# A change to a kernel

A Trainium2 kernel in raw Bass. Each change is traced through the code before it is run; then its result is given, and at the end why.

## The inputs

From the reference program:

~~~python
D_MODEL = 1024
BATCH = 1
SEQ = 256
DEPTH = 1
MIX_WIDTH = D_MODEL
RWKV_WIDTH = MIX_WIDTH // 2
POOL_WIDTH = MIX_WIDTH - RWKV_WIDTH
HEAD_SIZE = 64
N_HEADS = RWKV_WIDTH // HEAD_SIZE
D_DECAY_LORA = max(32, int(round(1.8 * RWKV_WIDTH ** 0.5 / 32)) * 32)
D_AAA_LORA = max(32, int(round(1.8 * RWKV_WIDTH ** 0.5 / 32)) * 32)
D_GATE_LORA = max(32, int(round(0.6 * RWKV_WIDTH ** 0.8 / 32)) * 32)
POOL_WINDOWS = (2, 4, 8, 16)
N_POOL_GROUPS = len(POOL_WINDOWS)
POOL_GROUP = POOL_WIDTH // N_POOL_GROUPS
D_FF = 256 * ((8 * D_MODEL // 3 + 255) // 256)
SPLIT_SIZES = (RWKV_WIDTH, RWKV_WIDTH, RWKV_WIDTH, D_DECAY_LORA, D_AAA_LORA, D_GATE_LORA, POOL_WIDTH)
RWKV_COLS = sum(SPLIT_SIZES[:6])
IN_COLS = sum(SPLIT_SIZES)
RMS_EPS = 1e-6
GN_EPS = 64e-5
L2_EPS = 1e-12
MIX_WIDTH_2 = D_MODEL
HEAD_DIM = 64
SWA_Q_HEADS = 8
SWA_KV_HEADS = 2
SWA_GROUP = SWA_Q_HEADS // SWA_KV_HEADS
WINDOW = 128
BLOCK = 128
DIFF_HEADS = 4
DIFF_VDIM = 2 * HEAD_DIM
Q_BLOCK = 128
def setup_inputs(seed=0):
    out = dict(first_inputs(seed))
    for name, value in second_inputs(seed + 1).items():
        if name != "x":
            out[name + "_2"] = value
    return out
def setup_inputs(seed=0):
    import zlib
    import numpy as np
    out = dict(_drawn_inputs(seed))
    spreads = {}
    factors = {'w_lora_up': 5.965,
     'a0': 3.165,
     'ln_b': 2.758,
     'g_mix_2': 3.094,
     'sinks_2': 8.0,
     'g_diff_2': 5.406,
     'g_cross_2': 8.0,
     'g_mem_2': 8.0,
     'g_mlp_2': 9.703,
     'g_final_2': 7.953}
    for name, (base, spread) in spreads.items():
        noise = np.random.default_rng([zlib.crc32(name.encode()), seed]).standard_normal(out[name].shape)
        drawn = base * np.exp(spread * noise) if base else spread * noise
        out[name] = __import__('jax').numpy.asarray(drawn.astype(out[name].dtype))
    for name, factor in factors.items():
        out[name] = (out[name] * factor).astype(out[name].dtype)
    return out
~~~

## The kernel

This version passes the check below. Parts that the changes do not touch are left out, as marked.

~~~python
import math
from contextlib import ExitStack
import numpy as np
import concourse.bass as bass
from concourse import mybir
F32 = mybir.dt.float32
F32R = mybir.dt.float32r
I32 = mybir.dt.int32
ALU = mybir.AluOpType
ACT = mybir.ActivationFunctionType
AX_X = mybir.AxisListType.X
P = 128
D = 1024
T = 256
NT = T // P
KC = D // P
RW = 512
NF = RW // P
FF = 2816
FC = FF // P
# ... lines 21 to 26 left out
RMS_EPS = 1e-6
NORM_EPS = 1e-5
# ... lines 29 to 34 left out
RAW = 3
RING = 6
LEAD = 4
B_FFN1 = 0
B_WIN = B_FFN1 + 3 * FC
N_WIN = 18
B_WOUT = B_WIN + N_WIN
B_FFN2 = B_WOUT + KC
B_CKV = B_FFN2 + 3 * FC
N_CKV = 2 * KC
B_WIN2 = B_CKV + N_CKV
N_WIN2 = 18
B_WOUT2 = B_WIN2 + N_WIN2
B_CQ = B_WOUT2 + KC
B_CO = B_CQ + KC
B_MLP = B_CO + KC
N_UNITS = B_MLP + 2 * FC2
WIN_COLS = [LORA, LORA + P] + [x for f in range(NF) for x in (RW + f * P, f * P)] + \
           [POOL + g * P for g in range(NF)] + [2 * RW + f * P for f in range(NF)]
VEC_ROWS = {}
_at = 0
for _name, _n in (("ffn1_norm", 8), ("mix_norm", 8), ("ffn2_norm", 8), ("g_mix_2", 8), ("g_cross_2", 8),
                  ("g_mem_2", 8), ("g_mlp_2", 8), ("w0", 4), ("a0", 4), ("k_k", 4), ("k_a", 4), ("r_k", 4),
                  ("ln_w", 4), ("ln_b", 4), ("pool_scale", 4), ("mu_shift", 13), ("mu_tail", 1), ("g_diff_2", 1)):
    VEC_ROWS[_name] = _at
    _at += _n
# ... lines 61 to 72 stand in the diff
        a, n = CONST_COLS[name]
        c[:, a:a + n] = value
    i, j = np.arange(P)[:, None], np.arange(P)[None, :]
    put("ident", i == j)
# ... lines 77 to 82 left out
    for k in range(7):
# ... lines 84 to 86 left out
        if k == 0:
            put("lev0", upper.T)
    put("prev", np.where(j > i, 0.0, NEG))
    put("diag", np.where(j <= i, 0.0, NEG))
    t1 = np.arange(1, PAD + 1)
# ... lines 92 to 97 stand in the diff
    with ctx:
        def sb(name, shape, dt=F32):
# ... lines 100 to 103 left out
        X = sb("X", [P, NT, D])
        XT = sb("XT", [P, KC, 2 * T], F32R)
        H = sb("H", [P, 3, 2 * T], F32R)
        CON = sb("CON", [P, N_CONST])
        VEC = sb("VEC", [P, P])
# ... lines 109 to 111 left out
        SMALL = sb("SMALL", [P, 512])
        AN = 24 * 1024
        arena = sb("arena", [P, AN])
        PS = [ctx.enter_context(nc.psum_tensor(f"ps{i}", [P, 512], F32)) for i in range(8)]
        def ar(off, *shape):
            n = int(np.prod(shape))
            assert off + n <= AN, (off, shape)
            v = arena[:, off:off + n]
            if len(shape) == 2:
                v = v.rearrange("p (a b) -> p a b", a=shape[0])
            return v
        def con(name, rows=P):
            a, n = CONST_COLS[name]
            return CON[0:rows, a:a + n]
        def vec(name, i=0):
# ... lines 127 to 139 stand in the diff
        KTOK = ar(1024 * 3 + 512, RW)
        RB = ar(1024 * 8, 4, T)
# ... lines 142 to 154 left out
        LBUF = ar(EX, 2, T)
# ... lines 156 to 190 left out
        CSC = ar(2048, 4, 512)
        CPT = ar(4096, 4, 512)
# ... lines 193 to 205 stand in the diff
            sems("g_low g_sum silu u_low u_sum h_val h_hi h_ready")
        r_low, r_sum, r_hi, r_ready = \
            sems("r_low r_sum r_hi r_ready")
        w_zero, w_low, w_sum, w_mix, lora_act, lora_mm, sw_done, sa_done = \
            sems("w_zero w_low w_sum w_mix lora_act lora_mm sw_done sa_done")
        sg_done, sq_ready, ssq_mm, nrm_done, ec_ready, dec_done, kk_ready, bp_ready = \
            sems("sg_done sq_ready ssq_mm nrm_done ec_ready dec_done kk_ready bp_ready")
        bp_mm, bon_done, tok_mm, tok_ev = \
            sems("bp_mm bon_done tok_mm tok_ev")
        m_mm, m_ev, levmask, t_mm, t_ev, inv_mm, inv_ev, s_r_mm = \
            sems("m_mm m_ev levmask t_mm t_ev inv_mm inv_ev s_r_mm")
        s_r_ev, s_u_mm, s_u_ev, s_y_mm, s_y_ev, s_s_mm, s_s_ev = \
            sems("s_r_ev s_u_mm s_u_ev s_y_mm s_y_ev s_s_mm s_s_ev")
# ... lines 219 to 226 left out
        pt_ev, pv_mm, o_hi, od_ss, od_ms, od_std, od_norm, odt_mm = \
            sems("pt_ev pv_mm o_hi od_ss od_ms od_std od_norm odt_mm")
        c_low, c_sum, ct_mm, ct_ev = \
            sems("c_low c_sum ct_mm ct_ev")
        own_dve, = sems("own_dve")
# ... lines 232 to 235 left out
        class Count:
            def __init__(self):
                self.n = 0
# ... lines 239 to 244 stand in the diff
                ("diff", 1, [0, 2]), ("diff", 1, [1, 3]), ("diff", 1, [4, 6]), ("diff", 1, [5, 7]),
                ("diff", 0, [0, 2, 4, 6]), ("diff", 0, [1, 3, 5, 7])]
# ... lines 247 to 252 left out
        def _(sp):
            def load(n, dn, src):
                if n >= RAW:
                    sp.wait_ge(lo_ready, n - RAW + 1 + dn)
                dst = raw[:, n % RAW, :]
                if len(src.shape) == 3:
                    dst = dst.rearrange("p (c n) -> p c n", c=src.shape[1])
                sp.dma_start(dst, src).then_inc(raw_full[n % RAW], 16)
            def cols(name, lo=None):
                v = t[name][0].rearrange("(c p) n -> p c n", p=P)
# ... lines 263 to 285 stand in the diff
            sp.dma_start(LWG[0:32, :], t["g_lora_up"][0, 64:96, :]).then_inc(small_in, 16)
            sp.dma_start(WPL[:, :, :], t["w_pool"][0].rearrange("g c d -> c g d")).then_inc(small_in, 16)
            def load_ffn(b, pre, first):
# ... lines 289 to 292 left out
                with sp.Fori(0, 10) as i:
                    for k in range(2):
                        for m in range(3):
                            q = 3 * k + m
                            if m == 0:
                                src = cols(u)[:, :, bass.ds(i * (2 * P) + (k + 1) * P, P)]
                            elif m == 1:
                                src = rows(d)[:, bass.ds(i * 2 + k, 1), :]
                            else:
                                src = cols(g)[:, :, bass.ds(i * (2 * P) + (k + 2) * P, P)]
# ... lines 303 to 306 left out
            load_ffn(B_FFN1, "ffn1", True)
            for i, c in enumerate(WIN_COLS):
                load(B_WIN + i, 0, cols("w_in", c))
# ... lines 310 to 316 stand in the diff
            sp.dma_start(POSI.bitcast(I32), t["positions_2"].broadcast_to([P, T])).then_inc(pos_in, 16)
            for k, name in enumerate(("lambda_q1_2", "lambda_k1_2", "lambda_q2_2", "lambda_k2_2")):
                sp.dma_start(LAMV[:, k, :], t[name].broadcast_to([P, 64])).then_inc(pos_in, 16)
            sp.dma_start(SNK, t["sinks_2"].broadcast_to([P, 8])).then_inc(pos_in, 16)
# ... lines 321 to 331 left out
            up, down = cols("w_up_2"), rows("w_down_2")
            with sp.Fori(0, 10) as i:
                for k in range(3):
                    load(B_MLP + 1 + 2 * k, i * 6, up[:, :, bass.ds(i * (3 * P) + (k + 1) * P, P)])
                    load(B_MLP + 2 + 2 * k, i * 6, down[:, bass.ds(i * 3 + k, 1), :])
# ... lines 337 to 356 stand in the diff
                last.then_inc(unit_used, 1)
            def b_unit(n, dn, act, start=False, stop=False):
                pe.wait_ge(lo_ready, n + 1 + dn)
                s = n % RING
                for tt in range(NT):
                    hi = act[:, tt * P:(tt + 1) * P]
                    lo = act[:, T + tt * P:T + (tt + 1) * P]
# ... lines 364 to 400 stand in the diff
                    fs = slice(f * P, (f + 1) * P)
# ... lines 402 to 406 left out
                    mm(PS[6][:, T:2 * T], LWA[:, 1, fs], LW[0:64, :]).then_inc(lora_mm, 1)
                    mm(PS[7][:, 0:T], LWG[:, fs], LG[:, :]).then_inc(lora_mm, 1)
                def head_sums(src, ready, done):
                    pe.wait_ge(ready, 1)
                    for k in range(2):
                        mm(PS[6 + k][:, :], con("blk"), src[:, 2 * k:2 * k + 2, :]).then_inc(done, 1)
                pe.wait_ge(small_in, 16 * 5)
                pe.wait_ge(w_zero, 6)
# ... lines 415 to 421 stand in the diff
                        pe.wait_ge(sg_done, NF)
# ... lines 423 to 534 left out
            def attention():
                norm_t("mem")
                def turn_value(i):
# ... lines 538 to 541 left out
                    for tt in range(NT):
                        last = pe.transpose(PS[6 + i % 2][:, tt * P:(tt + 1) * P], CTM[:, i % 2, tt * P:(tt + 1) * P],
                                            ident)
                    last.then_inc(ct_mm, 1)
# ... lines 546 to 552 stand in the diff
                pe.wait_ge(ct_ev, KC)
                norm_t("mix2")
                n_rope = n_vt = 0
                for i in range(N_WIN2 + 1):
# ... lines 557 to 563 stand in the diff
                    pe.wait_ge(q_sum, k + 1)
# ... lines 565 to 571 left out
                    else:
                        if n_rope:
                            pe.wait_ge(rope_done, n_rope)
                        mm(PS[6][:, 0:T], con("swap32"), QKV[:, k, :]).then_inc(rope_mm, 1)
                        n_rope += 1
# ... lines 577 to 583 stand in the diff
                    nk = (n + 1) * P
                    for m, h in enumerate(maps):
                        hp = slice(64 * (h % 2), 64 * (h % 2) + 64)
# ... lines 587 to 635 left out
                for c in range(KC):
                    pe.wait_ge(yt_ready, KC + max(4, c + 1))
                    b_unit(B_WOUT2 + c, 0, XT[:, c, :], start=(c == 0), stop=(c == KC - 1))
            def cross():
                norm_t("cross")
# ... lines 641 to 648 stand in the diff
                        h = 2 * (j % 2) + m
                        pe.wait_ge(c_sum, N_CKV + 2 * h + 2)
                        for k in range(2):
                            last = mm(PS[j][:, m * T:(m + 1) * T], CQ[:, 2 * h + k, n * P:(n + 1) * P],
# ... lines 653 to 664 left out
                for h in range(4):
                    pe.wait_ge(pt_ev, 9 + h + 1)
                    for d in range(2):
                        for kb in range(2):
                            last = mm(PS[h][:, d * T:(d + 1) * T], CVT[:, kb, h * 2 * P + d * P:h * 2 * P + (d + 1) * P],
                                      CPT[:, h, kb * T:(kb + 1) * T], start=(kb == 0), stop=(kb == 1))
                    last.then_inc(pv_mm, 1)
                pe.wait_ge(yt_ready, 2 * KC + KC)
# ... lines 673 to 690 stand in the diff
                down(2, 6)
                with pe.Fori(0, 9) as i:
                    for k in range(3):
                        up(4 + k, 7 + 2 * k, i * 6, i * 3)
                        down(3 + k, 8 + 2 * k, i * 6, i * 3)
                up(31, 61)
# ... lines 697 to 717 stand in the diff
            def split_hi(n, i=None):
                c = 16 * (n // RAW + 1)
                act.wait_ge(raw_full[n % RAW], c if i is None else i * (16 * RING // RAW) + c)
                if n >= RING:
                    act.wait_ge(unit_used, n - RING + 1 if i is None else i * RING + (n - RING + 1))
                act.activation(whi[:, n % RING, :], raw[:, n % RAW, :], ACT.Copy).then_inc(hi_ready, 1)
            splits = Count()
            def split_to(n):
# ... lines 726 to 738 stand in the diff
                    act.wait_ge(tp, 4 * q + b + 1)
                    for c in (2 * b, 2 * b + 1):
                        ins = act.activation(XT[:, c, 0:T], PS[4 + b][:, (c % 2) * T:(c % 2 + 1) * T], ACT.Copy,
                            scale=vec(gain, c))
                        if c % 2:
                            ins.then_inc(xt_hi, 1)
            def ffn(b, f):
                J = FC * f
                def chunk(j, i=None):
                    dj, dn = (0, 0) if i is None else (i * 2, i * 6)
# ... lines 749 to 789 left out
            def mix():
# ... lines 791 to 848 left out
                for k in range(2):
                    act.wait_ge(gn_var, k + 1)
                    act.activation(GV[:, 2 * k:2 * k + 2, :], GV[:, 2 * k:2 * k + 2, :],
                        ACT.Sqrt).then_inc(gn_std, 1)
# ... lines 853 to 855 left out
                for c in range(KC):
# ... lines 857 to 871 stand in the diff
                    value(i)
                norm_hi("mix2", "g_mix_2")
# ... lines 874 to 920 left out
                for h in range(4):
                    act.wait_ge(odt_mm, h // 2 + 1)
                    ins = act.activation(XT[:, 4 + h, 0:T], PS[4 + h // 2][:, (h % 2) * T:(h % 2 + 1) * T], ACT.Copy,
                        scale=GD8)
# ... lines 925 to 928 left out
            def value(i):
                k = i - KC
                act.wait_ge(ct_mm, k + 1)
# ... lines 932 to 939 stand in the diff
                split_to(B_CO + RING)
# ... lines 941 to 958 left out
            def mlp():
                def chunk(j, i=None):
                    dj, dn = (0, 0) if i is None else (i * 3, i * 6)
# ... lines 962 to 971 left out
                    act.wait_ge(h_val, 2 * FC + j + 1 + dj)
                    if j >= 3:
                        act.wait_ge(unit_used, B_MLP + 2 * (j - 3) + 2 + 1 + dn)
# ... lines 975 to 978 left out
                with act.Fori(0, 9) as i:
                    for k in range(3):
# ... lines 981 to 1009 stand in the diff
            add, sub, mul, mx, mn = ALU.add, ALU.subtract, ALU.mult, ALU.max, ALU.min
            def split_lo(n, i=None):
                dve.wait_ge(hi_ready, n + 1 if i is None else i * RING + (n + 1))
                if n >= RING:
                    dve.wait_ge(unit_used, n - RING + 1 if i is None else i * RING + (n - RING + 1))
                dve.tensor_tensor(wlo[:, n % RING, :], raw[:, n % RAW, :], whi[:, n % RING, :].bitcast(F32),
                    sub).then_inc(lo_ready, 1)
            splits = Count()
            def split_to(n):
# ... lines 1019 to 1039 stand in the diff
                    return dve.tensor_tensor(XT[:, c, T:2 * T], ps, hi, sub)
                return dve.scalar_tensor_tensor(XT[:, c, T:2 * T], ps, scale, hi, mul, sub)
            def norm_lo(name, gain):
                q = NTP[name]
                for b in range(4):
                    dve.wait_ge(xt_hi, 4 * q + b + 1)
# ... lines 1046 to 1060 stand in the diff
                    dj = 0 if i is None else i * 2
                    q = j % 2
# ... lines 1063 to 1069 left out
                    dve.wait_ge(g_low, J + j + 1 + dj)
                    dve.tensor_tensor(GS[:, q, :], PS[4 + q][:, 0:T], GL[:, q, :], add).then_inc(g_sum, 1)
# ... lines 1072 to 1075 left out
                    dve.wait_ge(u_sum, J + j + 1 + dj)
                    dve.wait_ge(silu, J + j + 1 + dj)
                    dve.tensor_tensor(HS[:, q, :], SG[:, q, :], US[:, q, :], mul).then_inc(h_val, 1)
                    dve.wait_ge(h_val, J + j + 1 + dj)
                    dve.wait_ge(h_hi, J + j + 1 + dj)
                    dve.tensor_tensor(H[:, q, T:2 * T], HS[:, q, :], H[:, q, 0:T].bitcast(F32),
                        sub).then_inc(h_ready, 1)
# ... lines 1083 to 1085 left out
                with dve.Fori(0, 9) as i:
                    for k in range(2):
# ... lines 1088 to 1094 stand in the diff
                    n = B_WIN + i
                    split_to(n + LEAD + 1)
                    dve.wait_ge(w_low, i + 1)
                    ps, low = PS[4 + i % 2][:, 0:T], WLOW[:, i % 2, :]
                    if 10 <= i < 14:
                        dve.tensor_tensor(PP[:, i - 10, PAD:], ps, low, add).then_inc(w_sum, 1)
                    else:
                        dst = LBUF[:, i, :] if i < 2 else PV[:, i - 14, :] if i >= 14 else \
# ... lines 1103 to 1137 left out
                            ins = dve.scalar_tensor_tensor(DP[:, f, :], PR[:, f, :], vec("r_k", f), K2[:, f, :], mul,
                                mul)
# ... lines 1140 to 1241 left out
                for k in range(2):
# ... lines 1243 to 1249 left out
                    for f in (2 * k, 2 * k + 1):
                        dve.tensor_scalar(YO[:, f, :], YO[:, f, :], vec("ln_w", f), vec("ln_b", f), mul,
                            add).then_inc(own_dve, own.next())
                    dve.wait_ge(own_dve, own.n)
                    dve.tensor_tensor(YO[:, fs, :], YO[:, fs, :], BON[:, fs, :], add).then_inc(own_dve,
# ... lines 1255 to 1258 left out
                for f in range(NF):
                    dve.wait_ge(y_hi, f + 1)
# ... lines 1261 to 1267 stand in the diff
                dve.wait_ge(pos_in, 16 * 6)
                dve.tensor_copy(POSF, POSI.bitcast(I32)).then_inc(own_dve, own.next())
                dve.wait_ge(own_dve, own.n)
                dve.tensor_scalar(ANG, POSF, con("freq"), None, mul).then_inc(own_dve, own.next())
                dve.wait_ge(own_dve, own.n)
                for k, turn in ((0, 0.25), (1, 0.0)):
                    dve.tensor_scalar(RA[k], ANG, 1.0 / (2 * math.pi), turn, mul, add).then_inc(own_dve,
                        own.next())
                    dve.wait_ge(own_dve, own.n)
                    dve.tensor_scalar(RA[k], RA[k], big, -big, add, add).then_inc(own_dve, own.next())
                    dve.wait_ge(own_dve, own.n)
                    dve.scalar_tensor_tensor(RA[2 + k], RA[k], -C1, ANG, mul, add).then_inc(own_dve, own.next())
# ... lines 1280 to 1288 left out
                dve.tensor_scalar(RA[1], RA[1], con("sign"), None, mul).then_inc(rope_arg, 1)
                for k in range(2):
# ... lines 1291 to 1297 left out
                    else:
# ... lines 1299 to 1308 stand in the diff
                    k = i - KC
                    if k >= 2:
                        dve.wait_ge(ct_mm, k - 1)
# ... lines 1312 to 1318 stand in the diff
                dve.wait_ge(lam_arg, 1)
                n_rope = 0
                for i in range(N_WIN2 + 1):
                    if i < N_WIN2:
                        split_to(B_WIN2 + i + LEAD + 1)
                        dve.wait_ge(q_low, i + 1)
                        dve.tensor_tensor(QKV[:, i, :], PS[4 + i % 2][:, 0:T], CLOW[:, i % 2, :],
                            add).then_inc(q_sum, 1)
# ... lines 1327 to 1431 left out
                for h in range(4):
                    dve.wait_ge(o_hi, 2 + h // 2 + 1)
# ... lines 1434 to 1442 stand in the diff
                    dve.wait_ge(c_low, N_CKV + i + 1)
                    dve.tensor_tensor(CQ[:, i, :], PS[4 + i % 2][:, 0:T], CLOW[:, i % 2, :],
                        add).then_inc(c_sum, 1)
# ... lines 1446 to 1471 left out
                for h in range(4):
                    dve.wait_ge(o_hi, 4 + h + 1)
                    for d in range(2):
# ... lines 1475 to 1481 stand in the diff
                    q = j % 3
                    for k in range(2):
                        if k:
                            dve.wait_ge(r_low, j + 1 + dj)
                            dve.tensor_tensor(US[:, q, :], PS[4 + q][:, 0:T], UL[:, q, :], add).then_inc(r_sum, 1)
# ... lines 1487 to 1489 left out
                    dve.wait_ge(r_sum, j + 1 + dj)
                    dve.scalar_tensor_tensor(HS[:, q, :], US[:, q, :], 0.0, US[:, q, :], mx, mul).then_inc(h_val, 1)
                    dve.wait_ge(h_val, 2 * FC + j + 1 + dj)
                    dve.wait_ge(r_hi, j + 1 + dj)
# ... lines 1494 to 1498 left out
                with dve.Fori(0, 9) as i:
                    for k in range(3):
# ... lines 1501 to 1528 stand in the diff
            pool.wait_ge(rows_zero, 1)
# ... lines 1530 to 1534 left out
            for k, (dst, src, g) in enumerate(((A, PP, 0), (B, A, 1), (A, B, 2), (B, A, 3))):
# ... lines 1536 to 1538 left out
                pool.tensor_tensor(dst[:, g:, 2 * n - 1:], src[:, g:, 2 * n - 1:], src[:, g:, n - 1:PAD + T - n],
                                   ALU.add).then_inc(shift_ready, 1)
# ... lines 1541 to 1558 left out
def kernel(**inputs):
# ... lines 1560 to 1565 left out
    for name in NAMES_IN:
        a = _np.ascontiguousarray(inputs[name])
        arrays[f"in_{name}"] = a
        handles[name] = nc.dram_tensor(f"in_{name}", a.shape, _mybir.dt.from_np(a.dtype), kind="ExternalInput").ap()
    c = constants()
    arrays["in_consts"] = c
    handles["consts"] = nc.dram_tensor("in_consts", c.shape, _mybir.dt.float32, kind="ExternalInput").ap()
# ... lines 1573 to 1576 left out
~~~

## The check

Each version is built for the chip and then run in the instruction-level simulator with its race detector on. The run must end, and the outputs must be finite and agree with the reference within bounds. A version can fail by a data race, a semaphore race, a deadlock, NaN or inf, wrong values, a read of memory that it has not written, or a refusal by the build. The simulator fills memory that was never written with NaN and refuses most reads of bytes that still belong to an earlier tile. The race detector takes semaphore waits and drains, with what follows from them, as order. Queue order serves between TensorE's matmuls and transposes, except in the row-tile case below; on another engine it does not order a compute instruction's write after an earlier compute instruction's read, whatever the distance. It also counts as data races, when nothing orders them, two engines on one PSUM bank and 32-partition quadrant, reads included; two matmuls from different row tiles of one tiling mode into one bank and quadrant; and two Pool instructions in which different Q7 cores both read or both write the same 16 partitions, the cores being counted from each operand's start partition. A wait on an engine's compute instruction covers its earlier compute instructions. Most reads of SBUF or PSUM bytes last written under another tensor's name are refused, padding included.

## Change 1, to the kernel above

~~~diff
--- before.py
+++ after.py
@@ -61,12 +61,13 @@
 N_VEC = _at
 CONST_COLS = {}
 _at = 0
-for _name, _n in [("ident", P), ("swap32", P), ("swap64", P), ("blk", P), ("lt", P), ("gt", P), ("le", P),
+for _name, _n in [("ident", P), ("eps", 1), ("eps_block", 1), ("swap32", P), ("swap64", P), ("blk", P), ("lt", P), ("gt", P), ("le", P),
                   ("lev0t", P), ("lev0", P)] + [(f"lev{k}t", P) for k in range(1, 7)] + \
                  [("prev", P), ("diag", P), ("invc", 4 * PAD), ("freq", 1), ("sign", 1)]:
     CONST_COLS[_name] = (_at, _n)
     _at += _n
 N_CONST = _at
+N_FIRST = CONST_COLS["swap32"][0]
 def constants():
     c = np.zeros((P, N_CONST), np.float32)
     def put(name, value):
@@ -92,6 +93,8 @@
     put("invc", np.concatenate([1.0 / np.minimum(t1, w) for w in WINDOWS])[None])
     put("freq", (np.float32(10000.0) ** (-(2 * (np.arange(P) % 32)).astype(np.float32) / np.float32(64)))[:, None])
     put("sign", np.where(np.arange(P) % 64 < 32, -1.0, 1.0)[:, None])
+    put("eps", RMS_EPS)
+    put("eps_block", NORM_EPS)
     return c
 def build(nc, t, out):
     ctx = ExitStack()
@@ -127,13 +130,14 @@
             c = VEC_ROWS[name] + i
             return VEC[:, c:c + 1]
         ident = con("ident")
-        XN = ar(0, NT, D)
+        DIAG = ar(0, NT, P)
         GL, GS, SG, UL, US, HS = (ar(2048 + 768 * k, 3, T) for k in range(6))
         SQJ = ar(6656, D)
         ROWS = ar(8192, P)
+        FIRST = ar(8320, P)[0:KC, :]
         GFIN = ar(8192, D)
         MEMX = ar(11008, NT, D)
-        SS, MS, RR = (SMALL[:, 328 + 2 * k:330 + 2 * k] for k in range(3))
+        SS, MS, RR = SMALL[:, 328:330], SMALL[:, 332:334], SMALL[:, 334:336]
         PR, PK, PV, SW, AA, GG, KK, K2, CC, EC, IP, BON = (ar(1024 * k, NF, T) for k in range(12))
         VTOK = ar(1024 * 1, NT, RW)
         BTOK = ar(1024 * 3, RW)
@@ -193,13 +197,13 @@
         CNM, CSUM, CREC = (ar(6144 + 8 * k, 8) for k in range(3))
         def sems(names):
             return [ctx.enter_context(nc.semaphore(n)) for n in names.split()]
-        unit_used, hi_ready, lo_ready = \
-            sems("unit_used hi_ready lo_ready")
-        const_in, rows_zero, rows_in, x_in, mem_in, small_in, gain_in, pos_in = \
-            sems("const_in rows_zero rows_in x_in mem_in small_in gain_in pos_in")
+        unit_used, half_used, hi_ready, lo_ready = \
+            sems("unit_used half_used hi_ready lo_ready")
+        const_in, table_in, rows_zero, rows_in, first_in, x_in, mem_in, small_in, gain_in, pos_in = \
+            sems("const_in table_in rows_zero rows_in first_in x_in mem_in small_in gain_in pos_in")
         out_done, = sems("out_done")
-        vec_tp, vec_ready, ss, ms_ready, rs, xn, tp, xt_hi = \
-            sems("vec_tp vec_ready ss ms_ready rs xn tp xt_hi")
+        vec_tp, vec_ready, ss, rms, xn, tp, xt_hi = \
+            sems("vec_tp vec_ready ss rms xn tp xt_hi")
         xt_ready, x_upd = \
             sems("xt_ready x_upd")
         g_low, g_sum, silu, u_low, u_sum, h_val, h_hi, h_ready = \
@@ -239,6 +243,7 @@
             def next(self):
                 self.n += 1
                 return 1
+        RMS_NORMS = (0, 1, 2, 4)
         NTP = {"ffn1": 0, "mix": 1, "ffn2": 2, "mem": 3, "mix2": 4, "cross": 5, "mlp": 6}
         JOBS = [("swa", 1, [0, 2]), ("swa", 1, [4, 6]), ("swa", 1, [1, 3]), ("swa", 1, [5, 7]),
                 ("swa", 0, [0, 2, 4, 6]), ("swa", 0, [1, 3, 5, 7]),
@@ -263,23 +268,26 @@
                 return v[:, :, lo:lo + P] if lo is not None else v
             def rows(name):
                 return t[name][0].rearrange("(j p) n -> p j n", p=P)
-            sp.dma_start(X[:, :, :], t["x"][0].rearrange("(a p) n -> p a n", p=P)).then_inc(x_in, 16)
-            sp.dma_start(CON[:, :], t["consts"]).then_inc(const_in, 16)
+            for tt in range(NT):
+                sp.dma_start(X[:, tt, :], t["x"][0, tt * P:(tt + 1) * P, :]).then_inc(x_in, 16)
+            sp.dma_start(CON[:, 0:N_FIRST], t["consts"][:, 0:N_FIRST]).then_inc(const_in, 16)
+            sp.dma_start(FIRST, t["ffn1_norm"][0].rearrange("(a b) -> a b", b=P)).then_inc(first_in, 16)
             for n in range(RAW):
                 load(n, 0, cols(("ffn1_w_gate", "ffn1_w_up")[n % 2], (n // 2) * P))
             sp.wait_ge(rows_zero, 1)
-            for name in ("ffn1_norm", "mix_norm", "ffn2_norm", "g_mix_2", "g_cross_2", "g_mem_2", "g_mlp_2",
+            for name in ("mix_norm", "ffn2_norm", "g_mix_2", "g_cross_2", "g_mem_2", "g_mlp_2",
                          "w0", "a0", "k_k", "k_a", "ln_w", "ln_b", "pool_scale", "g_diff_2"):
-                r = VEC_ROWS[name]
+                r = VEC_ROWS[name] - KC
                 n = t[name].shape[1] // P
                 sp.dma_start(ROWS[r:r + n, :], t[name][0].rearrange("(a b) -> a b", b=P)).then_inc(rows_in, 16)
-            r = VEC_ROWS["r_k"]
+            r = VEC_ROWS["r_k"] - KC
             sp.dma_start(ROWS[r:r + 4, :], t["r_k"][0].rearrange("(a h) d -> a (h d)", h=2)).then_inc(rows_in,
                 16)
-            r = VEC_ROWS["mu_shift"]
+            r = VEC_ROWS["mu_shift"] - KC
             sp.dma_start(ROWS[r:r + 13, :], t["mu_shift"][0, 0:13 * P].rearrange("(a b) -> a b",
                 b=P)).then_inc(rows_in, 16)
             sp.dma_start(ROWS[r + 13:r + 14, 0:32], t["mu_shift"][:, 13 * P:POOL]).then_inc(rows_in, 16)
+            sp.dma_start(CON[:, N_FIRST:], t["consts"][:, N_FIRST:]).then_inc(table_in, 16)
             sp.dma_start(LWA[0:32, 0, :], t["w_lora_up"][0]).then_inc(small_in, 16)
             sp.dma_start(LWA[32:64, 1, :], t["a_lora_up"][0]).then_inc(small_in, 16)
             sp.dma_start(LWG[64:128, :], t["g_lora_up"][0, 0:64, :]).then_inc(small_in, 16)
@@ -310,7 +318,7 @@
             for i, c in enumerate((4, 5, 6, 7, 0, 1, 2, 3)):
                 load(B_WOUT + i, 0, rows("w_out")[:, c:c + 1, :])
             load_ffn(B_FFN2, "ffn2", False)
-            sp.wait_ge(x_upd, 2)
+            sp.wait_ge(x_upd, 4 * 2)
             sp.dma_start(GFIN, t["final_norm"].rearrange("(a n) -> a n", a=1).broadcast_to([P,
                 D])).then_inc(gain_in, 16)
             sp.dma_start(MEMX, t["mem_2"][0].rearrange("(a p) n -> p a n", p=P)).then_inc(mem_in, 16)
@@ -337,20 +345,22 @@
             load(B_MLP + 61, 0, cols("w_up_2", 31 * P))
             load(B_MLP + 62, 0, down[:, 30:31, :])
             load(B_MLP + 63, 0, down[:, 31:32, :])
-            sp.wait_ge(x_upd, 5)
+            sp.wait_ge(x_upd, 4 * 5)
             sp.dma_start(GFIN, t["g_final_2"].rearrange("(a n) -> a n", a=1).broadcast_to([P,
                 D])).then_inc(gain_in, 16)
-            sp.wait_ge(x_upd, 8)
+            sp.wait_ge(x_upd, 4 * 8)
             sp.dma_start(out[0].rearrange("(a p) n -> p a n", p=P), X[:, :, :]).then_inc(out_done, 16)
             sp.wait_ge(out_done, 16)
         @block.tensor
         def _(pe):
             def mm(o, st, mv, start=True, stop=True):
                 return pe.matmul(o, st, mv, start=start, stop=stop, skip_group_check=True)
-            def a_unit(n, dn, bank):
+            def a_unit(n, dn, bank, after=None):
                 pe.wait_ge(lo_ready, n + 1 + dn)
                 s = n % RING
                 for c in range(KC):
+                    if after and c % 2 == 0:
+                        pe.wait_ge(xt_ready, 4 * NTP[after] + c // 2 + 1)
                     cs = slice(c * P, (c + 1) * P)
                     mm(bank[:, :], whi[:, s, cs], XT[:, c, :], start=(c == 0), stop=(c == KC - 1))
                     last = mm(bank[:, 0:T], wlo[:, s, cs], XT[:, c, 0:T], start=False, stop=(c == KC - 1))
@@ -364,37 +374,43 @@
                     for st, wt, a, z in ((hi, whi, start, False), (hi, wlo, False, False), (lo, whi, False, stop)):
                         for h in range(2):
                             last = mm(PS[2 * tt + h][:, :], st, wt[:, s, 512 * h:512 * h + 512], start=a, stop=z)
+                    if stop and tt == 0:
+                        last.then_inc(half_used, 1)
                 last.then_inc(unit_used, 1)
             def norm_t(name):
                 q = NTP[name]
-                pe.wait_ge(xn, 2 * q + 2)
-                src = MEMX if name == "mem" else XN
-                for b in range(4):
-                    for c in (2 * b, 2 * b + 1):
-                        for tt in range(NT):
-                            last = pe.transpose(PS[4 + b][:, (c % 2) * T + tt * P:(c % 2) * T + (tt + 1) * P],
-                                                src[:, tt, c * P:(c + 1) * P], ident)
-                    last.then_inc(tp, 1)
-                pe.wait_ge(xt_ready, 4 * q + 4)
+                src = MEMX if name == "mem" else X
+                for tt in range(NT):
+                    pe.wait_ge(xn, 2 * q + tt + 1)
+                    for b in range(4):
+                        for c in (2 * b, 2 * b + 1):
+                            last = mm(PS[4 + b][:, (c % 2) * T + tt * P:(c % 2) * T + (tt + 1) * P],
+                                      src[:, tt, c * P:(c + 1) * P], DIAG[:, tt, :])
+                        if tt == NT - 1:
+                            last.then_inc(tp, 1)
             def ffn(b, f):
                 J = FC * f
-                def gate_up(j, n, dn=0, dj=0):
+                def gate_up(j, n, dn=0, dj=0, after=None):
                     if J + j >= 2:
                         pe.wait_ge(h_ready, J + j - 1 + dj)
-                    a_unit(b + n, dn, PS[4 + j % 2])
+                    a_unit(b + n, dn, PS[4 + j % 2], after)
                     a_unit(b + n + 1, dn, PS[6 + j % 2])
                 def down(j, n, dn=0, dj=0, **k):
                     pe.wait_ge(h_ready, J + j + 1 + dj)
                     b_unit(b + n, dn, H[:, j % 2, :], **k)
-                for k in range(4):
-                    mm(PS[k][:, :], con("gt", 1), CON[0:1, 0:512], start=True, stop=False)
-                gate_up(0, 0)
+                gate_up(0, 0, after=("ffn1", "ffn2")[f])
                 gate_up(1, 2)
-                down(0, 4)
+                down(0, 4, start=True)
                 with pe.Fori(0, 10) as i:
                     for k in range(2):
                         gate_up(2 + k, 5 + 3 * k, i * 6, i * 2)
                         down(1 + k, 7 + 3 * k, i * 6, i * 2)
+                if f == 0:
+                    pe.wait_ge(table_in, 16)
+                    pe.wait_ge(rows_in, 16 * 17)
+                    pe.wait_ge(h_ready, FC)
+                    pe.transpose(PS[7][:, KC:N_VEC], ROWS[0:N_VEC - KC, :],
+                                 ident[0:N_VEC - KC, 0:N_VEC - KC]).then_inc(vec_tp, 1)
                 down(21, 65, stop=True)
             def mix():
                 def lora(f):
@@ -415,7 +431,7 @@
                 for i in range(N_WIN):
                     if i >= 2:
                         pe.wait_ge(w_sum, i - 1)
-                    a_unit(B_WIN + i, 0, PS[4 + i % 2])
+                    a_unit(B_WIN + i, 0, PS[4 + i % 2], None if i else "mix")
                     if 3 <= i < 3 + NF:
                         lora(i - 3)
                     if i == 12:
@@ -546,7 +562,7 @@
                 for i in range(N_CKV):
                     if i >= 2:
                         pe.wait_ge(c_sum, i - 1)
-                    a_unit(B_CKV + i, 0, PS[4 + i % 2])
+                    a_unit(B_CKV + i, 0, PS[4 + i % 2], None if i else "mem")
                     if i - 1 >= KC:
                         turn_value(i - 1)
                 turn_value(N_CKV - 1)
@@ -557,7 +573,7 @@
                     if i < N_WIN2:
                         if i >= 2:
                             pe.wait_ge(q_sum, i - 1)
-                        a_unit(B_WIN2 + i, 0, PS[4 + i % 2])
+                        a_unit(B_WIN2 + i, 0, PS[4 + i % 2], None if i else "mix2")
                     k = i - 1
                     if k < 0:
                         continue
@@ -577,7 +593,7 @@
                 pe.wait_ge(rope_done, n_rope)
                 mm(PS[6][:, 0:T], con("swap64"), QKV[:, 4, :]).then_inc(rope_mm, 1)
                 pe.wait_ge(rope_done, n_rope + 1)
-                pe.wait_ge(x_upd, 3)
+                pe.wait_ge(x_upd, 4 * 3)
                 for j, (kind, n, maps) in enumerate(JOBS):
                     if j >= 4:
                         pe.wait_ge(sc_sum, j - 3)
@@ -641,8 +657,8 @@
                 for i in range(KC):
                     if i >= 2:
                         pe.wait_ge(c_sum, N_CKV + i - 1)
-                    a_unit(B_CQ + i, 0, PS[4 + i % 2])
-                pe.wait_ge(x_upd, 5)
+                    a_unit(B_CQ + i, 0, PS[4 + i % 2], None if i else "cross")
+                pe.wait_ge(x_upd, 4 * 5)
                 for j in range(4):
                     n = j // 2
                     for m in range(2):
@@ -673,18 +689,16 @@
                 for c in range(KC):
                     b_unit(B_CO + c, 0, XT[:, c, :], start=(c == 0), stop=(c == KC - 1))
             def mlp():
-                def up(j, n, dn=0, dj=0):
+                def up(j, n, dn=0, dj=0, after=None):
                     if j >= 3:
                         pe.wait_ge(r_ready, j - 2 + dj)
-                    a_unit(B_MLP + n, dn, PS[4 + j % 3])
+                    a_unit(B_MLP + n, dn, PS[4 + j % 3], after)
                 def down(j, n, dn=0, dj=0, **k):
                     pe.wait_ge(r_ready, j + 1 + dj)
                     b_unit(B_MLP + n, dn, H[:, j % 3, :], **k)
-                for k in range(4):
-                    mm(PS[k][:, :], con("gt", 1), CON[0:1, 0:512], start=True, stop=False)
-                up(0, 0)
+                up(0, 0, after="mlp")
                 up(1, 1)
-                down(0, 2)
+                down(0, 2, start=True)
                 up(2, 3)
                 down(1, 4)
                 up(3, 5)
@@ -697,21 +711,22 @@
                 down(30, 62)
                 down(31, 63, stop=True)
             pe.wait_ge(const_in, 16)
-            pe.wait_ge(rows_in, 16 * 18)
-            pe.transpose(PS[7][:, 0:N_VEC], ROWS[0:N_VEC, :], ident[0:N_VEC, 0:N_VEC]).then_inc(vec_tp, 1)
+            pe.wait_ge(first_in, 16)
+            pe.transpose(PS[7][:, 0:KC], FIRST, ident[0:KC, 0:KC]).then_inc(vec_tp, 1)
             pe.wait_ge(vec_ready, 1)
             norm_t("ffn1")
             ffn(B_FFN1, 0)
+            pe.wait_ge(vec_ready, 2)
             norm_t("mix")
-            pe.wait_ge(x_upd, 1)
+            pe.wait_ge(x_upd, 4 * 1)
             mix()
             norm_t("ffn2")
-            pe.wait_ge(x_upd, 2)
+            pe.wait_ge(x_upd, 4 * 2)
             ffn(B_FFN2, 1)
             attention()
             cross()
             norm_t("mlp")
-            pe.wait_ge(x_upd, 6)
+            pe.wait_ge(x_upd, 4 * 6)
             mlp()
         @block.scalar
         def _(act):
@@ -726,13 +741,18 @@
                 while splits.n < min(n, N_UNITS):
                     split_hi(splits.n)
                     splits.next()
-            def norm_sums(q, src):
+            def norm_sums(q, src, upd):
+                if q:
+                    act.activation(SMALL[:, 346 + q:347 + q], con("eps"), ACT.Sqrt)
                 for tt in range(NT):
-                    if 2 * q + tt:
+                    if upd:
+                        act.wait_ge(x_upd, 4 * (upd - 1) + 2 * tt + 2)
+                    if q + tt:
                         act.wait_ge(ss, 2 * q + tt)
                     act.activation(SQJ, src[:, tt, :], ACT.Square, accum_out=SS[:, tt:tt + 1]).then_inc(ss, 1)
-                act.wait_ge(ms_ready, q + 1)
-                act.activation(MS, MS, ACT.Sqrt).then_inc(rs, 1)
+                    act.wait_ge(ss, 2 * q + tt + 1)
+                    act.activation(MS[:, tt:tt + 1], SS[:, tt:tt + 1], ACT.Sqrt, scale=1.0 / D,
+                                   bias=con("eps" if q in RMS_NORMS else "eps_block")).then_inc(rms, 1)
             def norm_hi(name, gain):
                 q = NTP[name]
                 for b in range(4):
@@ -857,15 +877,13 @@
                     split_to(B_WOUT + c + LEAD + 1)
             def attention():
                 act.wait_ge(mem_in, 16)
-                norm_sums(3, MEMX)
+                norm_sums(3, MEMX, 0)
                 norm_hi("mem", "g_mem_2")
-                act.wait_ge(x_upd, 3)
-                norm_sums(4, X)
+                norm_sums(4, X, 3)
                 for i in range(N_CKV):
                     low(i, B_CKV + i, PS[4 + i % 2], CLOW, c_low, c_sum)
                     if i == 2:
-                        act.wait_ge(x_upd, 4)
-                        norm_sums(5, X)
+                        norm_sums(5, X, 4)
                     if i - 2 >= KC:
                         value(i - 2)
                 for i in (N_CKV - 2, N_CKV - 1):
@@ -932,8 +950,7 @@
                 act.activation(CVT[:, :, k * P:(k + 1) * P], PS[6 + i % 2][:, 0:T].rearrange("p (a b) -> p a b",
                     a=NT), ACT.Copy).then_inc(ct_ev, 1)
             def cross():
-                act.wait_ge(x_upd, 5)
-                norm_sums(6, X)
+                norm_sums(6, X, 5)
                 norm_hi("cross", "g_cross_2")
                 for i in range(KC):
                     low(i, B_CQ + i, PS[4 + i % 2], CLOW, c_low, c_sum, N_CKV)
@@ -981,29 +998,26 @@
                         chunk(3 + k, i)
                 for j in (30, 31):
                     chunk(j)
-            act.wait_ge(x_in, 16)
+            act.wait_ge(const_in, 16)
+            act.wait_ge(x_in, 32)
+            norm_sums(0, X, 0)
             split_to(2)
-            norm_sums(0, X)
-            split_to(LEAD)
             act.wait_ge(vec_ready, 1)
             norm_hi("ffn1", "ffn1_norm")
             ffn(B_FFN1, 0)
-            act.wait_ge(x_upd, 1)
-            norm_sums(1, X)
+            norm_sums(1, X, 1)
+            act.wait_ge(vec_ready, 2)
             norm_hi("mix", "mix_norm")
             mix()
-            act.wait_ge(x_upd, 2)
-            norm_sums(2, X)
+            norm_sums(2, X, 2)
             norm_hi("ffn2", "ffn2_norm")
             ffn(B_FFN2, 1)
             attention()
             cross()
-            act.wait_ge(x_upd, 6)
-            norm_sums(7, X)
+            norm_sums(7, X, 6)
             norm_hi("mlp", "g_mlp_2")
             mlp()
-            act.wait_ge(x_upd, 7)
-            norm_sums(8, X)
+            norm_sums(8, X, 7)
         @block.vector
         def _(dve):
             own = Count()
@@ -1019,21 +1033,17 @@
                 while splits.n < min(n, N_UNITS):
                     split_lo(splits.n)
                     splits.next()
-            def norm(q, eps, src=X, dst=XN):
-                dve.wait_ge(ss, 2 * q + 2)
-                dve.tensor_scalar(MS, SS, 1.0 / D, eps, mul, add).then_inc(ms_ready, 1)
-                dve.wait_ge(rs, q + 1)
-                dve.reciprocal(RR, MS).then_inc(own_dve, own.next())
-                dve.wait_ge(own_dve, own.n)
-                for k in range(NT):
-                    if dst is None:
-                        ins = dve.scalar_tensor_tensor(X[:, k, :], X[:, k, :], RR[:, k:k + 1], GFIN, mul, mul)
-                        if k:
-                            ins.then_inc(x_upd, 1)
-                        else:
-                            ins.then_inc(own_dve, own.next())
+            def norm(q, in_place=False):
+                for tt in range(NT):
+                    dve.wait_ge(rms, 2 * q + tt + 1)
+                    dve.reciprocal(RR[:, tt:tt + 1], MS[:, tt:tt + 1]).then_inc(own_dve, own.next())
+                    dve.wait_ge(own_dve, own.n)
+                    if in_place:
+                        for h in range(2):
+                            xs, hs = X[:, tt, 512 * h:512 * h + 512], slice(512 * h, 512 * h + 512)
+                            dve.scalar_tensor_tensor(xs, xs, RR[:, tt:tt + 1], GFIN[:, hs], mul, mul).then_inc(x_upd, 1)
                     else:
-                        dve.tensor_scalar(dst[:, k, :], src[:, k, :], RR[:, k:k + 1], None, mul).then_inc(xn, 1)
+                        dve.tensor_scalar(DIAG[:, tt, :], ident, RR[:, tt:tt + 1], None, mul).then_inc(xn, 1)
             def rest(c, ps, scale=None):
                 hi = XT[:, c, 0:T].bitcast(F32)
                 if scale is None:
@@ -1046,15 +1056,13 @@
                     for c in (2 * b, 2 * b + 1):
                         ins = rest(c, PS[4 + b][:, (c % 2) * T:(c % 2 + 1) * T], vec(gain, c))
                     ins.then_inc(xt_ready, 1)
-            def update_x(end, factor):
-                dve.wait_ge(unit_used, end)
+            def update_x(nth, end, factor):
+                dve.wait_ge(half_used, nth)
                 for k in range(4):
+                    if k == 2:
+                        dve.wait_ge(unit_used, end)
                     xs = X[:, k // 2, (k % 2) * 512:(k % 2 + 1) * 512]
-                    ins = dve.scalar_tensor_tensor(xs, PS[k][:, :], factor, xs, mul, add)
-                    if k == 3:
-                        ins.then_inc(x_upd, 1)
-                    else:
-                        ins.then_inc(own_dve, own.next())
+                    dve.scalar_tensor_tensor(xs, PS[k][:, :], factor, xs, mul, add).then_inc(x_upd, 1)
             def ffn(b, f):
                 J = FC * f
                 def chunk(j, i=None):
@@ -1088,7 +1096,10 @@
                         chunk(2 + k, i)
                 chunk(20)
                 chunk(21)
-                update_x(b + 66, 0.5)
+                if f == 0:
+                    dve.wait_ge(vec_tp, 2)
+                    dve.tensor_copy(VEC[:, KC:N_VEC], PS[7][:, KC:N_VEC]).then_inc(vec_ready, 1)
+                update_x(2 * f + 1, b + 66, 0.5)
             def mix():
                 CC8 = CC.rearrange("p f (c s) -> p (f c) s", c=2)
                 for i, col in enumerate(WIN_COLS):
@@ -1261,7 +1272,7 @@
                     rest(f, YO[:, f, :]).then_inc(yt_ready, 1)
                 for c in range(KC):
                     split_to(B_WOUT + c + LEAD + 1)
-                update_x(B_WOUT + KC, 1.0)
+                update_x(2, B_WOUT + KC, 1.0)
             def rope_args():
                 C1, big = 6.28125, 12582912.0
                 C2 = float(np.float32(2 * math.pi - C1))
@@ -1299,10 +1310,10 @@
                         ins.then_inc(own_dve, own.next())
                 dve.tensor_scalar(GD8, vec("g_diff_2"), 1.0 - LAM_INIT, None, mul).then_inc(own_dve, own.next())
             def attention():
-                norm(3, NORM_EPS, MEMX, MEMX)
+                norm(3)
                 norm_lo("mem", "g_mem_2")
                 dve.wait_ge(gain_in, 16)
-                norm(4, RMS_EPS, dst=None)
+                norm(4, in_place=True)
                 for i in range(N_CKV):
                     split_to(B_CKV + i + LEAD + 1)
                     dve.wait_ge(c_low, i + 1)
@@ -1312,7 +1323,7 @@
                     dve.tensor_tensor(CK[:, i, :] if k < 0 else CTM[:, i % 2, :], PS[4 + i % 2][:, 0:T], CLOW[:,
                         i % 2, :], add).then_inc(c_sum, 1)
                     if i == 2:
-                        norm(5, NORM_EPS)
+                        norm(5)
                     if i == 6:
                         rope_args()
                 norm_lo("mix2", "g_mix_2")
@@ -1434,9 +1445,9 @@
                     rest(4 + h, PS[4 + h // 2][:, (h % 2) * T:(h % 2 + 1) * T], GD8).then_inc(yt_ready, 1)
                 for c in range(KC):
                     split_to(B_WOUT2 + c + LEAD + 1)
-                update_x(B_WOUT2 + KC, 1.0)
+                update_x(4, B_WOUT2 + KC, 1.0)
             def cross():
-                norm(6, NORM_EPS)
+                norm(6)
                 norm_lo("cross", "g_cross_2")
                 for i in range(KC):
                     split_to(B_CQ + i + LEAD + 1)
@@ -1475,7 +1486,7 @@
                         rest(2 * h + d, PS[h][:, d * T:(d + 1) * T]).then_inc(yt_ready, 1)
                 for c in range(KC):
                     split_to(B_CO + c + LEAD + 1)
-                update_x(B_CO + KC, 1.0)
+                update_x(5, B_CO + KC, 1.0)
             def mlp():
                 def chunk(j, i=None):
                     dj = 0 if i is None else i * 3
@@ -1501,28 +1512,28 @@
                         chunk(3 + k, i)
                 for j in (30, 31):
                     chunk(j)
-                update_x(N_UNITS, 1.0)
-            split_to(1)
+                update_x(6, N_UNITS, 1.0)
             dve.wait_ge(vec_tp, 1)
-            dve.tensor_copy(VEC[:, 0:N_VEC], PS[7][:, 0:N_VEC]).then_inc(vec_ready, 1)
-            norm(0, RMS_EPS)
+            dve.tensor_copy(VEC[:, 0:KC], PS[7][:, 0:KC]).then_inc(vec_ready, 1)
+            norm(0)
             dve.wait_ge(vec_ready, 1)
-            split_to(LEAD)
+            split_to(2)
             norm_lo("ffn1", "ffn1_norm")
             ffn(B_FFN1, 0)
-            norm(1, RMS_EPS)
+            norm(1)
+            dve.wait_ge(vec_ready, 2)
             norm_lo("mix", "mix_norm")
             mix()
-            norm(2, RMS_EPS)
+            norm(2)
             norm_lo("ffn2", "ffn2_norm")
             ffn(B_FFN2, 1)
             attention()
             cross()
-            norm(7, NORM_EPS)
+            norm(7)
             norm_lo("mlp", "g_mlp_2")
             mlp()
             dve.wait_ge(gain_in, 32)
-            norm(8, NORM_EPS, dst=None)
+            norm(8, in_place=True)
         @block.gpsimd
         def _(pool):
             pool.memset(ROWS, 0.0).then_inc(rows_zero, 1)
~~~

### Trace

1. The diff in order.
   - Constants: `eps`, `eps_block` go in after `ident`; `N_FIRST` marks the `swap32` column.
   - Views: `XN` becomes `DIAG` (arena 0..255); `FIRST` is at 8320..8447; `MS` and `RR` move within `SMALL`.
   - Semaphores: adds `half_used`, `table_in`, `first_in`, `rms`; drops `ms_ready`, `rs`.
   - Loads: X in two DMAs, CON in two, `ffn1_norm` apart from `ROWS`.
   - PE: `a_unit` gets `after`; `b_unit` increments `half_used`; `norm_t` multiplies X by `DIAG` into PS[4..7]; the zeroing matmuls go; a second vec transpose enters `ffn` 0.
   - ACT: `norm_sums` takes the square root per tile. DVE: `norm` writes `DIAG`; `update_x` counts four per call.
   - Initial split depth falls to 2; `x_upd` waits are scaled.

2. Constants. `ident` is 0..127, `eps` 128, `eps_block` 129, so `N_FIRST` = 130. Who orders the late part, on `table_in`? PE waits it in `ffn` 0 before incrementing `vec_tp` to 2. DVE waits `vec_tp` 2; ACT waits `vec_ready` 2 before `norm_hi("mix")`. Before that only `ident` and the eps columns are read: PE and ACT wait `const_in`, and DVE reads `ident` after `rms`, which ACT raises after `const_in`. Closed.

3. Rows. Vector rows total 56 + 32 + 13 + 1 + 1 = 103, less 8 is 95. The list has 14 names, plus `r_k`, plus two `mu_shift` pieces: 17 DMAs, matching `16 * 17`. Rows shift by `KC` and the transpose lands in columns 8..102, so `vec` indices hold. The `mu_tail` padding is memset before `rows_zero`. `FIRST` is filled whole, 8 by 128.

4. Does anything overwrite `ROWS` now that it lives to the end of ffn1? FFN buffers end at 6656 and `SQJ` at 7680; `CC` at 8192 is written in mix, after `vec_tp` 2. Other early writers of 8320 would be in lines left out; nothing printed reaches it.

5. `norm_t` arithmetic. The skill's TensorE page gives a matmul as `lhsT.T @ rhs`; stationary X block transposed times diag(1/rms) gives x[t,c]·rr[t] at [c,t]. Both operands are fp32 SBUF, output fp32, 128 columns. Each matmul has start=True and fills its own columns. Could the start for tt=1 spoil tt=0? Per the Trainium skill's PSUM page, `first_mm` clears bits and not data, and nothing accumulates here. Data survives.

6. `xn` counts. `norm` 0,1,2,3,5,6,7 give two each; 4 and 8 are in place. `mix2` has q=4, waiting 9 and 10: norms 0..3 make 8, norm 5 makes 9 and 10. `mlp`, q=6, waits 13 and 14, from norm 7. All match.

7. The removed `xt_ready` wait: can `a_unit` hit a bank still being read? The first unit writes PS[4], at c=0 waiting `xt_ready` 4q+1. DVE raises that after reading PS[4], and it had waited `xt_hi`, so ACT is done there too. c=2,4,6 wait for 4q+2, +3, +4, matching chunk pairs in XT. PS[5..7] are entered only by later units, after 4q+4. No conflict.

8. Are PS[4..7] free when `norm_t` starts at the first `xn`? For ffn1 PE waits `vec_ready` 1. For mix, `vec_ready` 2 covers the PS[7] copy, and the last chunk's `h_ready` was waited. For mix2, `ct_ev` KC covers the CKV evacuations. For ffn2, mem, cross and mlp, `xn` follows DVE's `update_x`, and for the ACT side `rms` follows ACT's preceding section. Ordered.

9. `half_used`. Only a `stop` unit at tt=0 increments: ffn1 1, mix 2, ffn2 3, W_OUT2 4, CO 5, MLP 6; `update_x` uses 1, 2, 3, 4, 5, 6. The mix `b_unit` call is left out. DVE then reads PS[0], PS[1] while PE writes PS[2], PS[3]: different banks. k=2 waits `unit_used`.

10. `x_upd`: 4, 8, 12, then norm 4 gives 16, W_OUT2 20, CO 24, MLP 28, norm 8 gives 32. sp waits 8, 20, 32; PE 4, 8, 12, 20, 24. `norm_sums(5, X, 4)` waits 14 then 16, both halves of each tile. `norm_sums(8, X, 7)` waits 26 and 28. Exact.

11. Zeroing removed: `down(0, ..., start=True)` makes the first matmul of each of PS[0..3] a start, since tt and h cover four banks. Before that PE waits `x_upd` 8 (ffn2) or 24 (mlp), so DVE has finished reading.

12. Reuse of `SS`, `MS`, `RR`, `DIAG`, where queue order is no cover. `SS`: the Sqrt reading it raises `rms`; the next Square follows an `x_upd` or `tp` wait descending from that `rms`. Tightest is 4 to 5: `x_upd` 14 needs `rms` 9 for tt=0, 16 needs 10 for tt=1. `MS` is rewritten after the reciprocal behind the same waits. `RR` in norm 5 follows `rms` 11, behind `x_upd` 14, so its readers are done. `DIAG` is rewritten after `xt_hi`, hence after `tp`. `SQJ` writes are spaced by `ss`.

13. X is now read by PE. `update_x` writes it after `half_used`, later on PE than the `norm_t`. The in-place norm 4 runs after the ffn2 reads, and mix2 reads after `xn` 9. MEMX is ordered through `rms` behind `mem_in`.

14. Epsilon: `RMS_NORMS` is 0, 1, 2, 4, as the old calls had; Sqrt(SS/D + eps) is the same quantity. The spare Sqrt writes `SMALL` 347..354 and `RR` takes 334..335; other `SMALL` columns are in lines left out, so an overlap is neither shown nor excluded.

15. Deadlock? ACT does norm 0, then two splits; DVE does vec copy, norm, two splits. PE's first pair needs `lo_ready` 1 and 2. Later splits come from the FFN code, in lines left out; the printed mix loop splits before its wait. sp load 3 needs `lo_ready` 1, which depends on no later load. PE's `vec_tp` 2 precedes `down(21)`, and DVE waits it before `half_used`: no cycle.

16. Forecast: counts, banks and reuse all close. The riskiest new access is the first `a_unit` writing PS[4] while later banks are still evacuated, closed by `pe.wait_ge(xt_ready, 4 * NTP[after] + c // 2 + 1)`. What remains is unseen `SMALL` columns. A pass is expected.

Verdict before the run: it passes the check (chance of passing: 86 in 100).

### Result

The version passed the check.

## Why change 1 passed

A near version failed with a semaphore race:

~~~text
SemaphoreRace: SP (I-77) increments semaphore 104:const_in from 16 to 32 and is not ordered after Activation (I-3694)'s wait for it >= 16, which can be met by SP (I-54) (incremented it to 16) and also by this update: on hardware the wait may pass after either.
~~~

From that version to this one:

~~~diff
--- before.py
+++ after.py
@@ -200,6 +200,6 @@
         unit_used, half_used, hi_ready, lo_ready = \
             sems("unit_used half_used hi_ready lo_ready")
-        const_in, rows_zero, rows_in, first_in, x_in, mem_in, small_in, gain_in, pos_in = \
-            sems("const_in rows_zero rows_in first_in x_in mem_in small_in gain_in pos_in")
+        const_in, table_in, rows_zero, rows_in, first_in, x_in, mem_in, small_in, gain_in, pos_in = \
+            sems("const_in table_in rows_zero rows_in first_in x_in mem_in small_in gain_in pos_in")
         out_done, = sems("out_done")
         vec_tp, vec_ready, ss, rms, xn, tp, xt_hi = \
@@ -288,5 +288,5 @@
                 b=P)).then_inc(rows_in, 16)
             sp.dma_start(ROWS[r + 13:r + 14, 0:32], t["mu_shift"][:, 13 * P:POOL]).then_inc(rows_in, 16)
-            sp.dma_start(CON[:, N_FIRST:], t["consts"][:, N_FIRST:]).then_inc(const_in, 16)
+            sp.dma_start(CON[:, N_FIRST:], t["consts"][:, N_FIRST:]).then_inc(table_in, 16)
             sp.dma_start(LWA[0:32, 0, :], t["w_lora_up"][0]).then_inc(small_in, 16)
             sp.dma_start(LWA[32:64, 1, :], t["a_lora_up"][0]).then_inc(small_in, 16)
@@ -407,5 +407,5 @@
                         down(1 + k, 7 + 3 * k, i * 6, i * 2)
                 if f == 0:
-                    pe.wait_ge(const_in, 32)
+                    pe.wait_ge(table_in, 16)
                     pe.wait_ge(rows_in, 16 * 17)
                     pe.wait_ge(h_ready, FC)
@@ -1002,5 +1002,5 @@
             act.wait_ge(x_in, 32)
             norm_sums(0, X, 0)
-            split_to(LEAD)
+            split_to(2)
             act.wait_ge(vec_ready, 1)
             norm_hi("ffn1", "ffn1_norm")
@@ -1514,9 +1514,9 @@
                     chunk(j)
                 update_x(6, N_UNITS, 1.0)
-            split_to(1)
             dve.wait_ge(vec_tp, 1)
             dve.tensor_copy(VEC[:, 0:KC], PS[7][:, 0:KC]).then_inc(vec_ready, 1)
             norm(0)
             dve.wait_ge(vec_ready, 1)
+            split_to(2)
             norm_lo("ffn1", "ffn1_norm")
             ffn(B_FFN1, 0)
~~~

The easiest break was the constant table, now loaded in two DMAs. Activation and the tensor engine wait for the first part, and the tensor engine later waits for the rest. In the near version both DMAs raised `const_in`: the first brought it to 16, the second to 32. The message says Activation's wait for >= 16 could be met by SP (I-54) "and also by this update", SP (I-77), and that nothing orders I-77's increment after that wait. The wait is `act.wait_ge(const_in, 16)`, the only wait on `const_in` that Activation is shown making, and the update is the load of `CON[:, N_FIRST:]`, which this version moves to another semaphore.

Here that load ends in `.then_inc(table_in, 16)` and the tensor engine uses `pe.wait_ge(table_in, 16)`. So `const_in` has one increment, 0 to 16, and a wait for 16 has one meaning. The rule comes from the message. The skill's DMA page gives the chip's reason: a DMA's semaphore climbs as up to 16 engines finish separately, so two DMAs in flight on one semaphore can fill each other's count.

The data stay ordered too: `vec_tp` 2 follows the `table_in` wait, and `vec_ready` 2 follows `vec_tp` 2. The near version also differed in split depths (`split_to(LEAD)`, `split_to(1)`); the message does not concern those lines.

The trace in hindsight. The forecast was right. Step 2 came nearest the cause: it traced `table_in` to its readers, but as data order; it never asked whether two loads sharing one semaphore would race, which is what the near version shows. Step 12 says of `SS` that the next Square follows "an `x_upd` or `tp` wait"; that holds for norm 3 too, whose `upd` is 0, because ACT has by then waited `tp` in `norm_hi("ffn2", "ffn2_norm")`. Steps 4, 9, 14 and 15 rested on left-out lines: other writers near 8320, the W_OUT `b_unit` call, other `SMALL` columns, FFN split order. The pass settles those for the check.

To carry over. When one load is split into two DMAs and a consumer waits only for the first, check that the second raises its own semaphore or is ordered after that wait or after the first's increment, and that every reader of the second part descends from a wait on it.
